# A change to a kernel

A Trainium2 kernel in raw Bass. Each change is traced through the code before it is run; then its result is given, and at the end why.

## The inputs

From the reference program:

~~~python
D_MODEL = 2048
BATCH = 1
SEQ = 256
DEPTH = 1
PLE_DIM = 256
A_HEADS = 16
A_KV_GROUPS = 4
A_REP = A_HEADS // A_KV_GROUPS
HEAD_DIM = 64
A_WIDTH = A_HEADS * HEAD_DIM
A_KV_WIDTH = A_KV_GROUPS * HEAD_DIM
CMP_LEN = 32
CMP_STRIDE = 16
CMP_RATIO = CMP_LEN // CMP_STRIDE
SEL_BLOCK = 64
SEL_TOP_N = 16
WINDOW = 512
Q_BLOCK = 128
FORCE_BONUS = 1000.0
B_WIDTH = D_MODEL // 2
B_GROUPS = 8
B_GROUP_DIM = B_WIDTH // B_GROUPS
B_CHUNK = 128
N_BRANCHES = 2
NEG = -1e30
EPS = 1e-6
IN_SPLITS = [A_WIDTH,
             6 * A_KV_WIDTH,
             3 * A_HEADS,
             A_WIDTH,
             2 * B_WIDTH,
             B_WIDTH,
             N_BRANCHES * D_MODEL]
IN_WIDTH = int(sum(IN_SPLITS))
SPLIT_IDX = [int(c) for c in np.cumsum(IN_SPLITS)[:-1]]
DEPTH_2 = 2
N_META = 16
GRID_W = 64
EPS_2 = 1e-5
N_EVEN = (DEPTH_2 + 1) // 2
N_ODD = DEPTH_2 // 2
SSD_HEAD_DIM = 64
SSD_WIDTH = D_MODEL
SSD_HEADS = SSD_WIDTH // SSD_HEAD_DIM
SSD_GROUPS = 8
SSD_STATE = 128
def setup_inputs(seed=0):
    out = dict(first_inputs(seed))
    for name, value in second_inputs(seed + 1).items():
        if name != "x":
            out[name + "_2"] = value
    return out
def setup_inputs(seed=0):
    import zlib
    import numpy as np
    out = dict(_drawn_inputs(seed))
    spreads = {}
    factors = {'cmp_pe_k': 8.0,
     'cmp_w1_k': 3.673,
     'cmp_w2_k': 3.627,
     'cmp_pe_v': 5.703,
     'ln_v_g': 7.526,
     'ln_v_b': 8.0,
     'sgu_b': 4.974,
     'e_norm_g_2': 3.155,
     'e_conv_b_2': 3.18,
     'e_ssd_norm_g_2': 4.87,
     'e_dw_b_2': 7.323,
     'e_ln_g_2': 8.0,
     'e_ln_b_2': 8.0,
     'o_norm_g_2': 8.0,
     'o_rpb_2': 8.0,
     'final_norm_g_2': 22.166,
     'e_D_2': 37.911}
    for name, (base, spread) in spreads.items():
        noise = np.random.default_rng([zlib.crc32(name.encode()), seed]).standard_normal(out[name].shape)
        drawn = base * np.exp(spread * noise) if base else spread * noise
        out[name] = __import__('jax').numpy.asarray(drawn.astype(out[name].dtype))
    for name, factor in factors.items():
        out[name] = (out[name] * factor).astype(out[name].dtype)
    return out
~~~

## The kernel

This version passes the check below. Parts that the changes do not touch are left out, as marked.

~~~python
from contextlib import ExitStack
import concourse.bass as bass
from concourse import mybir
F = mybir.dt.float32
R = mybir.dt.float32r
ALU = mybir.AluOpType
ACT = mybir.ActivationFunctionType
AX = mybir.AxisListType
ds = bass.ds
P = 128
D = 2048
DT = D // P
S1 = 256
META = 16
T2 = S1 + META
HD = 64
NEG = -1e30
UNITS = 32
HEADS, GROUPS = 16, 4
CMP_LEN, CMP_STRIDE = 32, 16
# ... lines 21 to 23 left out
BW = 1024
BG = 8
EPS1 = 1e-6
SH, SG, SN = 32, 8, 128
K5, K31 = 5, 31
EPS2 = 1e-5
GRID = 64
KH, KWIN = 4, 16
C_GATE = AW + 6 * GROUPS * HD
C_ZA = C_GATE + 3 * HEADS
C_UV = C_ZA + AW
C_ZB = C_UV + 2 * BW
C_MERGE = C_ZB + BW
E_Z, E_XS, E_BC, E_DT = 0, D, 2 * D, 3 * D
# ... lines 38 to 45 stand in the diff
NROW = R_META + META
CH = 2048
RING = 4
SEED = 3
_STREAMS = [("kvc", 1, 4, 2), ("qa", 1, 4, 2), ("qb", 1, 4, 2), ("kvs", 1, 4, 2), ("gate", 0, 1, 1), ("kvw", 1, 4, 2), ("zuz", 8, 32, 16),
# ... lines 51 to 57 left out
        self.name, self.its, self.chunks, self.pairs, self.c0, self.p0 = name, its, chunks, pairs, c0, p0
        self.end = c0 + chunks
        self.ppi = pairs // its if its else pairs
ST = {}
_c = _p = 0
for _n, _i, _k, _q in _STREAMS:
    ST[_n] = Stream(_n, _i, _k, _q, _c, _p)
# ... lines 65 to 70 left out
_SPLITS = [("h1", 4), ("p", 1), ("oa1", 4), ("ob1", 4), ("merged", 4), ("x1", 4), ("h2", 4), ("ya", 4),
           ("yb", 4), ("h3", 4), ("o3", 4)]
SPL = {}
_g = 0
# ... lines 75 to 81 stand in the diff
    for _h in range(2):
        _who = LO_ENGINE.get(_n, "dve")
# ... lines 84 to 87 left out
TMPC = {"gg": 0, "z2": 8}
# ... lines 89 to 91 left out
    def do(self, ins):
        ins.then_inc(self.sem, 1)
        self.n += 1
    def sync(self, back=0):
        self.eng.wait_ge(self.sem, self.n - back)
def build(nc, A, out):
    with ExitStack() as ctx:
# ... lines 99 to 101 left out
        def S(name):
            if name not in sems:
                sems[name] = ctx.enter_context(nc.semaphore(name))
            return sems[name]
# ... lines 106 to 108 left out
        MH = sb("op_hi", [P, DT, T2], R)
        ML = sb("op_lo", [P, DT, T2], R)
        RES = sb("residual", [P, DT, T2])
        PC = sb("param_cols", [P, DT, NROW])
        ident = sb("ident", [P, P])
# ... lines 114 to 116 left out
        rstd = sb("rstd", [P, T2])
        ms = sb("ms", [P, T2])
        slopes = sb("slopes", [P, HEADS])
        nslopes = sb("nslopes", [P, HEADS])
        gates = sb("gates", [P, 2, 3 * HEADS])
        small = sb("small", [P, 64])
        Dcol = sb("d_cols", [P, DT])
        AN = 20352
        arena = sb("arena", [P, AN])
        ps = ctx.enter_context(nc.psum_tensor("ps", [P, 8, 512], F))
        def ar(off, *dims):
            n = 1
            for d in dims:
                n *= d
            assert off + n <= AN, (off, dims)
            v = arena[:, off:off + n]
            if len(dims) == 1:
                return v
            names = "abcd"[:len(dims)]
# ... lines 136 to 142 stand in the diff
        KX = ar(6144, 4, S1)
        SOb = ar(9856, 2, 2, S1)
# ... lines 145 to 147 left out
        W1 = [ar(6144, CMP_LEN, P), ar(10240, CMP_LEN, P)]
        W2 = [ar(5120, P), ar(5248, P)]
        peT = ar(5376, 2, CMP_LEN)
# ... lines 151 to 175 left out
        GA = ar(2048, 16, S1)
# ... lines 177 to 183 left out
        XBC = ar(4352, 32, T2)
# ... lines 185 to 210 left out
        YRS = ar(19444, T2)
# ... lines 212 to 226 left out
        bias_dram = nc.dram_tensor("bias_by_column", [SH, GRID, 7, GRID], F, kind="Internal").ap()
        cum_dram = nc.dram_tensor("cum_rows", [2 * SH, T2], F, kind="Internal").ap()
# ... lines 229 to 251 left out
        acc_free = S("acc_free")
        src_ready, mh_ready, ml_ready = S("src_ready"), S("mh_ready"), S("ml_ready")
# ... lines 254 to 300 left out
        def halves(eng, kind, c):
            for n in range(2):
                if kind == "act":
                    split_hi(eng, c, n)
                else:
                    split_lo(eng, kind, c, n)
# ... lines 307 to 321 left out
        def multiply(pe, s, i, n, NT, off=0, tile0=0, need=None):
# ... lines 323 to 344 left out
        def stream_pe(pe, name, NT=S1, off=0, tile0=0, need=None, lo=0, hi=None):
            s = ST[name]
            for i in range(lo, s.chunks if hi is None else hi):
                for n in range(2):
                    multiply(pe, s, i, n, NT, off, tile0, need)
# ... lines 350 to 367 left out
        def split_op_act(act, name, src, hi, per, free_at=0, only=None):
            g0, n = SPL[name]
            if free_at:
                act.wait_ge(half_done, 2 * free_at)
            for g in range(n) if only is None else [only]:
                act.wait_ge(src_ready, g0 + g + 1)
                nc.scalar.activation(hi(g), src(g), ACT.Copy).then_inc(mh_ready, 1)
        def split_op_dve(dve, name, src, hi, lo, g):
# ... lines 376 to 386 stand in the diff
                if by_group is not None:
                    act.wait_ge(by_group, g + 1)
                if e or g >= 2:
                    act.wait_ge(norm_sqfree, 4 * e + g - 1)
                nc.scalar.activation(SQX[:, g % 2, :, 0:NT], src(g), ACT.Square).then_inc(norm_sq, 1)
            act.wait_ge(norm_ms, e + 1)
            nc.scalar.activation(rstd[:, 0:NT], ms[:, 0:NT], ACT.Sqrt).then_inc(norm_rt, 1)
        def norm_pe(pe, name, NT, bank=4):
            e = NORM[name]
            for g in range(4):
                pe.wait_ge(norm_half, 4 * e + g + 1)
                for t in range(2):
                    mm = nc.tensor.matmul(ps[:, bank, 0:NT], ones[:, :], SQX[:, g % 2, t, 0:NT],
                                          start=(g == 0 and t == 0), stop=(g == 3 and t == 1))
                mm.then_inc(norm_sqfree, 1)
        def norm_dve(dve, v, name, NT, eps, bank=4, width=D):
            e = NORM[name]
            for g in range(4):
                dve.wait_ge(norm_sq, 4 * e + g + 1)
                nc.vector.tensor_tensor(SQX[:, g % 2, 0:2, 0:NT], SQX[:, g % 2, 0:2, 0:NT], SQX[:, g % 2, 2:4, 0:NT],
                                        ALU.add).then_inc(norm_half, 1)
            dve.wait_ge(norm_sqfree, 4 * e + 4)
            nc.vector.tensor_scalar(ms[:, 0:NT], ps[:, bank, 0:NT], 1.0 / width, eps, ALU.mult,
                                    ALU.add).then_inc(norm_ms, 1)
            dve.wait_ge(norm_rt, e + 1)
            v.do(nc.vector.reciprocal(rstd[:, 0:NT], rstd[:, 0:NT]))
            v.sync()
        def apply_dve(dve, v, name, src, row, NT, off=0, dst=None):
            g0, _ = SPL[name]
            at = (lambda g: SQX[:, g % 2, :, 0:NT]) if dst is None else dst
            for g in range(5):
                if g < 4:
                    if g >= 2 and dst is None:
                        dve.wait_ge(ml_ready, g0 + g - 1)
                    for t in range(4):
                        ins = nc.vector.scalar_tensor_tensor(
                            out=at(g)[:, t, :], in0=src(g)[:, t, :], scalar=PC[:, 4 * g + t, row:row + 1],
                            in1=rstd[:, 0:NT], op0=ALU.mult, op1=ALU.mult)
                    ins.then_inc(src_ready, 1)
                if g >= 1:
                    split_op_dve(dve, name, at, op(MH, NT), op(ML, NT), g - 1)
        sq_done, sq_used, sq_total = S("sq_done"), S("sq_used"), S("sq_total")
        def hi_scaled(act, name, src, row, g, free_at):
# ... lines 430 to 435 left out
            ins.then_inc(mh_ready, 1)
        def lo_scaled(dve, name, src, row, g):
            g0, _ = SPL[name]
            dve.wait_ge(mh_ready, g0 + g + 1)
            for t in range(4 * g, 4 * g + 4):
                x = src(t)
                NT = x.shape[-1]
                ins = nc.vector.scalar_tensor_tensor(out=ML[:, t, 0:NT], in0=x, scalar=PC[:, t, row:row + 1],
                                                     in1=MH[:, t, 0:NT].bitcast(F), op0=ALU.mult, op1=ALU.subtract)
            ins.then_inc(ml_ready, 1)
        def square_pair(act, e, j, src):
            if j >= 3:
                act.wait_ge(sq_used, 7 * e + j - 2)
            nc.scalar.activation(SQZ[:, 0 if j == 0 else 1 + j % 2, :, 0:src.shape[-1]], src, ACT.Square).then_inc(sq_done, 1)
        def sum_pair(dve, e, j, NT):
# ... lines 451 to 453 left out
            nc.vector.tensor_tensor(SQZ[:, 0, :, 0:NT], SQZ[:, 0, :, 0:NT], SQZ[:, 1 + j % 2, :, 0:NT], ALU.add).then_inc(sq_used, 1)
# ... lines 455 to 457 left out
                mm = nc.tensor.matmul(ps[:, bank, 0:NT], ones[:, :], SQZ[:, 0, k, 0:NT], start=(k == 0), stop=(k == 1))
            mm.then_inc(sq_total, 1)
# ... lines 460 to 479 stand in the diff
            load_chunk(sp_eng, s, 0, raw[s.c0 % RING][:, 0:DT * 48].rearrange("p (t n) -> p t n", t=DT),
                       W_in[:, :, C_GATE:C_ZA])
# ... lines 482 to 499 left out
            def load_rows(G):
                for hp in range(2):
                    sp_eng.wait_ge(S("rows_used"), G * 4 + (2 * hp - 2 + SEED))
                    src = bass.AP(cum_dram.tensor, G * (4 * T2) + hp * 2 * T2,
# ... lines 504 to 508 left out
            def load_bias(H):
                e = H % 6
                sp_eng.wait_ge(S("bias_used"), max(0, 2 * (H // 2) - 4) + SEED)
                for r in range(2):
                    row = KH - 1 - r
                    src = bass.AP(bias_dram.tensor, H * (GRID * 7 * GRID) + row * GRID,
# ... lines 515 to 535 left out
        def _(pool):
            g = Steps(pool, S("pool_step"))
            def side(name):
                stream_side(pool, "pool", name)
            def one(name, chunks=1):
                for i in range(chunks):
                    halves(pool, "pool", ST[name].c0 + i + 2)
            def diag(t, cmp, step):
                nc.gpsimd.affine_select(out=t[:, :], in_=ones[:, :], compare_op=cmp, fill=0.0, base=0,
                                        pattern=[[step, P]], channel_multiplier=-step).then_inc(S("consts_ready"), 1)
            g.do(nc.gpsimd.memset(ones[:, :], 1.0))
            g.sync()
# ... lines 548 to 571 stand in the diff
            g.do(nc.gpsimd.iota(dmi[:, 0:P], pattern=[[-1, P]], base=0, channel_multiplier=1))
            g.do(nc.gpsimd.iota(dmi[:, P:384], pattern=[[-1, S1]], base=P, channel_multiplier=1))
# ... lines 574 to 592 left out
            pool.sem_inc(S("masks_ready"), 1)
            pool.wait_ge(S("hid_summed"), 2)
            for half in range(2):
                ins = nc.gpsimd.memset(VCB[half], 0.0)
            ins.then_inc(S("vcb_zeroed"), 1)
            side("qb")
# ... lines 599 to 604 stand in the diff
            for n in ("upa", "upb", "out1", "pgate", "gv"):
                side(n)
            one("dt")
            for n in ("gg", "xs", "bc", "zb2", "z2", "oa", "ob", "v"):
                side(n)
            pool.wait_ge(S("bias_stored"), 7 * 16)
            pool.wait_ge(ml_ready, sum(SPL["h3"]))
# ... lines 612 to 623 left out
            pool.sem_inc(S("bias_used"), SEED)
# ... lines 625 to 633 left out
        def _(act):
            a = Steps(act, S("act_step"))
            def side(name, evac=None, **kw):
                stream_side(act, "act", name, evac, **kw)
# ... lines 638 to 647 left out
            def via_tmp(fn, name, NT):
                def evac(j, par):
                    if TMPC[name] + j >= 2:
# ... lines 651 to 682 stand in the diff
            side("qb", copy_to(qkvT[:, 4:8], ACT.Copy, S1, scale=HD ** -0.5))
            silu_hidden(1)
            side("kvs", copy_to(qkvT[:, 12:16], ACT.Copy, S1))
# ... lines 686 to 691 left out
            for h in range(HEADS):
                r = NC * (h % 8)
                nc.scalar.dma_start(VCB[h // 8][r:r + NC, (h % 8) * HD:(h % 8 + 1) * HD],
                                    VCN[0:NC, (h // 4) * HD:(h // 4 + 1) * HD]).then_inc(S("vcb_landed"), 16)
            act.wait_ge(S("cmp_shifted"), 1)
            nc.scalar.activation(Pc, Pc, ACT.Exp).then_inc(S("cmp_exp"), 1)
            def kvw_extra(i):
                if i == 2:
                    act.wait_ge(S("pct_psum"), 1)
                    nc.scalar.activation(PcT[0:120], ps[0:120, 6, :].rearrange("p (a b n) -> p a b n", a=2, b=2),
                                         ACT.Copy).then_inc(S("pct_ready"), 1)
# ... lines 703 to 709 left out
            def attn_exp(U):
                b, n = U % 2, P * (U % 4 // 2 + 1)
                act.wait_ge(S("a_negmax"), U + 1)
                for h in range(2):
                    ins = nc.scalar.activation(SOb[:, b, h, 0:n], SOb[:, b, h, 0:n], ACT.Exp, bias=small[:, 2 * b + h:2 * b + h + 1],
                                               accum_out=small[:, 8 + 2 * b + h:9 + 2 * b + h])
# ... lines 716 to 731 left out
            nc.scalar.dma_start(WS, A["sgu_w"][0].rearrange("g t s -> t g s")).then_inc(S("ws_landed"), 16)
# ... lines 733 to 736 left out
            for m in range(mg.chunks):
# ... lines 738 to 741 left out
                if m % 2 == 1:
# ... lines 743 to 745 left out
                    nc.scalar.activation(dst, ps[:, pairof((mg.p0 + j) % 2), 0:S1],
                                         ACT.Copy if j < 8 else ACT.Sigmoid).then_inc(acc_free, 1)
# ... lines 748 to 753 left out
                if m == 3:
                    nc.scalar.activation(ZB, ZB, ACT.Silu).then_inc(S("zb_silu"), 1)
# ... lines 756 to 763 stand in the diff
                if m == 9:
                    for i in range(4):
                        act.wait_ge(S("vn_psum"), i + 1)
                        nc.scalar.activation(VN[:, i // 2, 4 * (i % 2):4 * (i % 2) + 4, :],
                                             ps[:, 4 + i, :].rearrange("p (a n) -> p a n", a=4), ACT.Copy).then_inc(S("vn_ready"), 1)
# ... lines 769 to 773 left out
            for i in range(2):
                for j in range(4 * i, 4 * i + 4):
                    act.wait_ge(S("ple_psum"), j + 1)
                    nc.scalar.activation(PLEb[:, 2 * j:2 * j + 2, :], ps[:, pairof((s.p0 + j) % 2), 0:S1], ACT.Copy).then_inc(acc_free, 1)
# ... lines 778 to 823 left out
            for half in range(2):
                bc = XBC[:, 16 + 8 * half:24 + 8 * half, :]
# ... lines 826 to 857 left out
            nc.scalar.dma_start(TAB[0:SH, :, 48:48 + 31], A["o_rpb_2"][0][:, KH:KH + 7, :]).then_inc(S("tab_landed"), 16)
            def ya_square(j):
                act.wait_ge(S("tmp_used"), TMPC["z2"] + j + 1)
# ... lines 861 to 873 left out
            ya_hi(3, ST["z2"].end)
# ... lines 875 to 877 left out
            for row in range(7):
                nc.scalar.dma_start(bias_dram[:, :, row, :], bass.AP(tab_dram.tensor, row * P + GRID - 1,
                                                                     [[7 * P, SH], [-1, GRID], [1, GRID]])).then_inc(S("bias_stored"), 16)
# ... lines 881 to 888 stand in the diff
                        act.wait_ge(norm_sqfree, 4 * cf + g - 1)
                        nc.scalar.activation(SQX[:, g % 2, :, :], op(GU, T2)(g), ACT.Square).then_inc(norm_sq, 1)
                if i == 5:
                    act.wait_ge(norm_ms, cf + 1)
                    nc.scalar.activation(rstd[:, :], ms[:, :], ACT.Sqrt).then_inc(norm_rt, 1)
# ... lines 894 to 921 left out
            def vo_copies(tq):
                for kt in range(3):
                    i = 3 * tq + kt
                    act.wait_ge(S("vo_psum"), i + 1)
                    n = P if kt < 2 else META
                    nc.scalar.activation(VO[0:n, kt, 512 * tq:512 * tq + 512], ps[0:n, 4 + i % 4, :],
# ... lines 928 to 935 stand in the diff
            kq, z3 = ST["kq"], ST["z3"]
            def soft_exp(U):
                b = U % 2
                act.wait_ge(S("n_negmax"), U + 1)
                for e in range(2):
                    ins = nc.scalar.activation(SO[:, b, e, :], SO[:, b, e, :], ACT.Exp, bias=small[:, 16 + 2 * b + e:17 + 2 * b + e],
                                               accum_out=small[:, 20 + 2 * b + e:21 + 2 * b + e])
                ins.then_inc(S("n_exp"), 1)
            def pt_copies(U):
# ... lines 945 to 947 left out
                nc.scalar.activation(PT2[0:META], ps[0:META, 7, 0:S1].rearrange("p (e n) -> p e n", e=2), ACT.Copy).then_inc(S("n_pt"), 1)
# ... lines 949 to 978 left out
        def _(dve):
            v = Steps(dve, S("dve_step"))
            V = nc.vector
            def side(name, evac=None, **kw):
                stream_side(dve, "dve", name, evac, **kw)
            def one(name, chunks=1):
                for i in range(chunks):
                    halves(dve, "dve", ST[name].c0 + i + 2)
            def tl(j, base=0):
                return slice(base + 2 * j, base + 2 * j + 2)
            v.do(V.memset(small[:, :], 0.0))
# ... lines 990 to 1009 stand in the diff
                    dve.wait_ge(S("hid_summed"), 1)
                for half in range(2):
                    src = qkvT[:, 8 + 2 * j + half, :]
# ... lines 1013 to 1024 stand in the diff
                for half in range(2):
                    ins = V.tensor_scalar(KCD[HD * half:HD * (half + 1), gg, :],
                                          ps[o:o + HD, 5, NC * (gg // 2):NC * (gg // 2 + 1)], 1.0, None, ALU.mult)
# ... lines 1028 to 1043 left out
            V.tensor_tensor(Pc3, Pc3, cmx.unsqueeze(2).to_broadcast([P, 32, NC]), ALU.subtract).then_inc(S("cmp_shifted"), 1)
            def swap_halves(br, t):
                src = qkvT[:, 12 + 4 * br + t, :]
                V.tensor_copy(KX[0:HD, 2 * br + t, :], src[HD:P])
                V.tensor_copy(KX[HD:P, 2 * br + t, :], src[0:HD]).then_inc(S("kx_ready"), 1)
# ... lines 1049 to 1072 left out
            def attn_soft(U):
# ... lines 1074 to 1077 left out
                for h in range(2):
                    H = 2 * (U // 4) + h
# ... lines 1080 to 1084 left out
            def attn_norm(U):
                b, qb, branch = U % 2, U % 4 // 2, U % 2
# ... lines 1087 to 1095 left out
            def attn_take(U):
                i, qb = U // 4, U % 4 // 2
                dve.wait_ge(S("a_pv"), U + 1)
                at = P * (U % 4 // 2)
                V.tensor_copy(OA[:, i, P * qb:P * qb + P], ps[:, 7, at:at + P]).then_inc(S("a_acc"), 1)
# ... lines 1101 to 1111 left out
            for m in range(mg.chunks):
# ... lines 1113 to 1118 left out
                if m == 2:
                    dve.wait_ge(S("v_sum"), 1)
                    v.do(V.tensor_scalar(ms[:, 0:S1], ps[:, 4, 0:S1], 1.0 / BW, None, ALU.mult))
                    v.sync()
# ... lines 1123 to 1131 stand in the diff
                    for t in range(8):
                        v.do(V.scalar_tensor_tensor(out=Vv[:, t, :], in0=Vv[:, t, :], scalar=PC[:, t, R_LNV:R_LNV + 1],
                                                    in1=rstd[:, 0:S1], op0=ALU.mult, op1=ALU.mult))
# ... lines 1135 to 1138 left out
                if m == 8:
                    v.sync()
                    for t in range(8):
                        V.tensor_scalar(Vv[:, t, :], Vv[:, t, :], PC[:, 8 + t, R_LNV:R_LNV + 1], None, ALU.add).then_inc(S("v_normed"), 1)
# ... lines 1143 to 1169 left out
            def up_a(j, par):
                g_ = GA[:, tl(j), :]
# ... lines 1172 to 1282 left out
            def conv31(tile, part):
# ... lines 1284 to 1296 left out
                for n in range(cuts[part], cuts[part + 1]):
                    d = taps[n] - mid
                    lo, hi = max(0, -d), T2 - max(0, d)
# ... lines 1300 to 1322 left out
            def conv5(name, half):
                def evac(j, par):
# ... lines 1325 to 1330 left out
                    for tap in (0, 1, 3, 4):
                        d = tap - 2
                        lo, hi = max(0, -d), T2 - max(0, d)
# ... lines 1334 to 1343 left out
            side("xs", conv5("xs", 0), extra=conv_tile(4))
# ... lines 1345 to 1349 left out
            side("bc", conv5("bc", 1), extra=conv_tile(8))
# ... lines 1351 to 1383 left out
            for it in range(SG // 2):
                for gg in range(2):
# ... lines 1386 to 1388 left out
                    def masked_cb(cols):
                        for d, st, lo, hi, at in cols:
                            n = P if st < 2 else META
                            dlo, dn = P * st, n
                            src = ps[0:n, (6, 7, 5)[st], :]
# ... lines 1394 to 1418 left out
            def z2_times(j, par):
                times(XS, "z2", T2)(j, par)
                if j % 2 == 1:
                    dve.wait_ge(S("tmp_used"), TMPC["z2"] + j + 1)
                    dve.sem_inc(src_ready, 1)
# ... lines 1424 to 1429 left out
            side("z2", z2_times, extra=conv_tile(12), pre=z2_pre)
# ... lines 1431 to 1433 left out
            ya_lo(3)
            v.sync()
# ... lines 1436 to 1443 stand in the diff
                V.tensor_tensor(YT, ps[:, pairof(par), 0:T2], YRS.unsqueeze(1).to_broadcast([P, 2, T2]), ALU.mult).then_inc(acc_free, 1)
                dve.wait_ge(acc_free, ST["oa"].p0 + j + 1)
                r = RES[:, tl(j), 0:T2]
                v.do(V.tensor_tensor(r, r, YT, ALU.add))
                v.sync()
            cf = NORM["cf"]
            def cf_half(g):
                dve.wait_ge(norm_sq, 4 * cf + g + 1)
                V.tensor_tensor(SQX[:, g % 2, 0:2, :], SQX[:, g % 2, 0:2, :], SQX[:, g % 2, 2:4, :],
                                ALU.add).then_inc(norm_half, 1)
            def cf_steps(i):
# ... lines 1455 to 1460 left out
                if i in (1, 2):
                    for gq in (2 * i - 2, 2 * i - 1):
                        gu = op(GU, T2)(gq)
                        V.tensor_tensor(gu, gu, ms[:, :].unsqueeze(1).to_broadcast([P, 4, T2]), ALU.subtract).then_inc(S("cf_centred"), 1)
# ... lines 1465 to 1498 left out
            def ob_add(j, par):
                add_res(T2)(j, par)
                if j % 2 == 1:
                    dve.wait_ge(acc_free, ST["ob"].p0 + j + 1)
                    dve.sem_inc(src_ready, 1)
# ... lines 1504 to 1512 left out
            h3_lo(2)
            h3_lo(3)
# ... lines 1515 to 1522 stand in the diff
                V.scalar_tensor_tensor(out=dst[:, tl(j), 0:NT], in0=ps[:, pairof(p % 2), 0:NT], scalar=by,
                                       in1=rstd[:, off:off + NT].unsqueeze(1).to_broadcast([P, 2, NT]),
# ... lines 1525 to 1527 left out
            side("v", v_evac, extra=odd_scale)
# ... lines 1529 to 1539 left out
            def soft(U):
# ... lines 1541 to 1545 left out
                V.tensor_tensor(SO[:, b], BIAS[:, p:p + 2, qt, :], ps[:, 4:6, 0:T2], ALU.add).then_inc(S("bias_used"), 1)
# ... lines 1547 to 1574 left out
            def gate_o(i):
# ... lines 1576 to 1578 left out
                if i % 2 == 1:
                    dve.wait_ge(S("o_gated"), i + 1)
                    dve.sem_inc(src_ready, 1)
# ... lines 1582 to 1596 left out
            dve.sem_inc(S("odd_done"), 8)
            norm_dve(dve, v, "fin2", S1, EPS2)
            for t in range(DT):
                V.scalar_tensor_tensor(out=XF[:, t, :], in0=RES[:, t, META:T2], scalar=PC[:, t, R_FNORM:R_FNORM + 1],
                                       in1=rstd[:, 0:S1], op0=ALU.mult, op1=ALU.mult).then_inc(S("xf_ready"), 1)
            for i in range(8):
                dve.wait_ge(S("out_psum"), i + 1)
                V.tensor_copy(onat[:, i % 2, 512 * (i // 2):512 * (i // 2) + 512], ps[:, 4 + i % 4, :]).then_inc(S("out_ready"), 1)
        @block.tensor
# ... lines 1606 to 1637 stand in the diff
            T.matmul(ps[:, 5, 0:2 * NC], W2[0], hid.rearrange("p a n -> p (a n)"), start=True, stop=True).then_inc(S("kc_psum"), 1)
            hidden(1)
            stream_pe(pe, "kvs")
            pe.wait_ge(S("hid_ready"), 2)
            pe.wait_ge(S("kcd_ready"), 1)
            for a_ in range(2):
# ... lines 1644 to 1677 left out
            def a_scores(U):
                i, qb, branch = U // 4, U % 4 // 2, U % 2
# ... lines 1680 to 1690 left out
            def a_sums(U):
                i, qb, branch = U // 4, U % 4 // 2, U % 2
# ... lines 1693 to 1709 left out
            for U in range(UNITS):
                b, blocks = U % 2, U % 4 // 2 + 1
# ... lines 1712 to 1845 left out
            cf = NORM["cf"]
# ... lines 1847 to 1952 left out
~~~

## The check

Each version is built for the chip and then run in the instruction-level simulator with its race detector on. The run must end, and the outputs must be finite and agree with the reference within bounds. A version can fail by a data race, a semaphore race, a deadlock, NaN or inf, wrong values, a read of memory that it has not written, or a refusal by the build. The simulator fills memory that was never written with NaN and refuses most reads of bytes that still belong to an earlier tile.

## Change 1, to the kernel above

~~~diff
--- before.py
+++ after.py
@@ -38,8 +38,8 @@
 E_ZB = E_DT + 2 * SH
 E_GV = E_ZB + D
 E_GG = E_GV + D
-(R_NORM, R_FINAL, R_ENORM, R_SSD, R_ONORM, R_FNORM, R_LNG, R_LNB, R_DWB, R_LNV) = range(10)
-R_DW = 10
+(R_FINAL, R_ENORM, R_SSD, R_ONORM, R_FNORM, R_LNG, R_LNB, R_DWB, R_LNV) = range(9)
+R_DW = 9
 R_CW = R_DW + K31
 R_CB = R_CW + 2 * K5
 R_META = R_CB + 2
@@ -75,7 +75,7 @@
 for _n, _k in _SPLITS:
     SPL[_n] = (_g, _k)
     _g += _k
-LO_ENGINE = {"gg": "pool", "xs": "pool", "bc": "pool", "z2": "pool"}
+LO_ENGINE = {"kvc": "pool", "gg": "pool", "xs": "pool", "bc": "pool", "z2": "pool"}
 LO = []
 _done = {"dve": 0, "pool": 0}
 for _n in STREAM_OF:
@@ -136,7 +136,9 @@
             kw = {names[i]: dims[i] for i in range(len(dims))}
             return v.rearrange(f"p ({' '.join(names)}) -> p {' '.join(names)}", **kw)
         SQX = ar(16724, 2, 4, T2)
-        xnat = ar(0, 2, D)
+        xnat = ar(14336, 2, D)
+        hnat = ar(0, 2, D)
+        NGB = RES[:, 0:8, 0:S1]
         PR = ar(11392, D)
         qkvT = ar(0, 20, S1)
         Vn = ar(5120, 2, 2, S1)
@@ -376,11 +378,14 @@
             g0, n = SPL[name]
             dve.wait_ge(mh_ready, g0 + g + 1)
             nc.vector.tensor_tensor(lo(g), src(g), hi(g).bitcast(F), ALU.subtract).then_inc(ml_ready, 1)
+        def h1_psum(g):
+            b = 4 + 2 * (g % 2)
+            return ps[:, b:b + 2, :].rearrange("p b (a n) -> p (b a) n", a=2)
         def op(t, NT, n=4, tile0=0, off=0):
             return lambda g: t[:, tile0 + n * g:tile0 + n * (g + 1), off:off + NT]
         norm_sq, norm_sqfree = S("norm_sq"), S("norm_sqfree")
         norm_half, norm_ms, norm_rt = S("norm_half"), S("norm_ms"), S("norm_rt")
-        NORM = {n: i for i, n in enumerate(["h1", "fin1", "h2", "cf", "fin2"])}
+        NORM = {n: i for i, n in enumerate(["fin1", "h2", "cf", "fin2"])}
         def norm_act(act, name, src, NT, by_group=None):
             e = NORM[name]
             for g in range(4):
@@ -460,20 +465,8 @@
         block = ctx.enter_context(nc.Block())
         @block.sync
         def _(sp_eng):
-            nc.sync.dma_start(xnat, A["x"][0].rearrange("(t p) n -> p t n", p=P)).then_inc(S("x_landed"), 16)
-            rows = [("norm_g", R_NORM), ("e_norm_g_2", R_ENORM), ("e_ssd_norm_g_2", R_SSD),
-                    ("o_norm_g_2", R_ONORM), ("e_ln_g_2", R_LNG), ("e_ln_b_2", R_LNB), ("e_dw_b_2", R_DWB)]
-            srcs = [(A[n], r, 1) for n, r in rows]
-            srcs += [(A["final_g"].rearrange("(a n) -> a n", a=1), R_FINAL, 1),
-                     (A["final_norm_g_2"].rearrange("(a n) -> a n", a=1), R_FNORM, 1),
-                     (A["e_dw_w_2"][0], R_DW, K31),
-                     (A["e_conv_w_2"][0].rearrange("k (h n) -> (k h) n", h=2), R_CW, 2 * K5),
-                     (A["e_conv_b_2"].rearrange("a (h n) -> (a h) n", h=2), R_CB, 2),
-                     (A["meta_tokens_2"], R_META, META)]
-            for src, r, n in srcs:
-                nc.sync.dma_start(PR[r:r + n, :], src).then_inc(S("params_landed"), 16)
-            nc.sync.dma_start(PR[R_LNV:R_LNV + 1, 0:BW], A["ln_v_g"]).then_inc(S("params_landed"), 16)
-            nc.sync.dma_start(PR[R_LNV:R_LNV + 1, BW:D], A["ln_v_b"]).then_inc(S("params_landed"), 16)
+            for tt in range(2):
+                nc.sync.dma_start(xnat[:, tt], A["x"][0, P * tt:P * tt + P, :]).then_inc(S(f"x_landed_{tt}"), 16)
             for n in ("kvc", "qa", "qb", "kvs"):
                 load_stream(sp_eng, n)
             s = ST["gate"]
@@ -548,24 +541,43 @@
             diag(ident, ALU.is_equal, 1)
             diag(triF, ALU.is_ge, 1)
             diag(triB, ALU.is_ge, -1)
+            rows = [("e_norm_g_2", R_ENORM), ("e_ssd_norm_g_2", R_SSD),
+                    ("o_norm_g_2", R_ONORM), ("e_ln_g_2", R_LNG), ("e_ln_b_2", R_LNB), ("e_dw_b_2", R_DWB)]
+            srcs = [(A[n], r, 1) for n, r in rows]
+            srcs += [(A["final_g"].rearrange("(a n) -> a n", a=1), R_FINAL, 1),
+                     (A["final_norm_g_2"].rearrange("(a n) -> a n", a=1), R_FNORM, 1),
+                     (A["e_dw_w_2"][0], R_DW, K31),
+                     (A["e_conv_w_2"][0].rearrange("k (h n) -> (k h) n", h=2), R_CW, 2 * K5),
+                     (A["e_conv_b_2"].rearrange("a (h n) -> (a h) n", h=2), R_CB, 2),
+                     (A["meta_tokens_2"], R_META, META)]
+            for src, r, n in srcs:
+                nc.gpsimd.dma_start(PR[r:r + n, :], src).then_inc(S("params_landed"), 16)
+            nc.gpsimd.dma_start(PR[R_LNV:R_LNV + 1, 0:BW], A["ln_v_g"]).then_inc(S("params_landed"), 16)
+            nc.gpsimd.dma_start(PR[R_LNV:R_LNV + 1, BW:D], A["ln_v_b"]).then_inc(S("params_landed"), 16)
+            halves(pool, "pool", 0)
+            halves(pool, "pool", 1)
+            side("kvc")
             for h in range(HEADS):
                 sl = 2.0 ** (-8.0 * (h + 1) / HEADS)
                 nc.gpsimd.memset(slopes[:, h:h + 1], sl)
-                ins = nc.gpsimd.memset(nslopes[:, h:h + 1], -sl)
-            ins.then_inc(S("slopes_ready"), 1)
-            def zero_w1(j):
+                nc.gpsimd.memset(nslopes[:, h:h + 1], -sl)
+            def load_w1(j):
+                nm = "kv"[j]
                 g.do(nc.gpsimd.memset(W1[j], 0.0))
                 g.do(nc.gpsimd.memset(W2[j], 0.0))
                 g.sync()
-                pool.sem_inc(S("w1_zeroed"), 1)
-            zero_w1(0)
-            halves(pool, "pool", 0)
-            halves(pool, "pool", 1)
+                for half in range(2):
+                    o = slice(HD * half, HD * (half + 1))
+                    nc.gpsimd.dma_start(W1[j][o, :, HD * half:HD * (half + 1)],
+                                        A[f"cmp_w1_{nm}"][0].rearrange("l d e -> d l e")).then_inc(S(f"w1_landed_{nm}"), 16)
+                    nc.gpsimd.dma_start(W2[j][o, HD * half:HD * (half + 1)], A[f"cmp_w2_{nm}"][0]).then_inc(S(f"w1_landed_{nm}"), 16)
+                    nc.gpsimd.dma_start(peT[o, j, :], A[f"cmp_pe_{nm}"][0].rearrange("l d -> d l"),
+                                        allow_slow_non_contiguous=True).then_inc(S(f"w1_landed_{nm}"), 16)
+            load_w1(0)
             pool.wait_ge(S("pc_ready"), 4)
-            zero_w1(1)
-            side("kvc")
+            load_w1(1)
             side("qa")
-            pool.wait_ge(ml_ready, sum(SPL["h1"]))
+            pool.wait_ge(S("xT_copied"), 8)
             dci = dc_i.bitcast(mybir.dt.int32).rearrange("p (a n) -> p a n", a=2)
             g.do(nc.gpsimd.iota(dci, pattern=[[P, 2], [-CMP_STRIDE, NC]], base=-(CMP_LEN - 1), channel_multiplier=1))
             dmi = DMi.bitcast(mybir.dt.int32)
@@ -599,6 +611,9 @@
             side("kvs")
             one("gate")
             side("kvw")
+            for half in range(2):
+                src = bass.AP(A["e_D_2"].tensor, half, [[0, HD], [2, DT]])
+                nc.gpsimd.dma_start(Dcol[HD * half:HD * (half + 1), :], src, allow_slow_non_contiguous=True).then_inc(S("d_landed"), 16)
             for n in ("zuz", "merge"):
                 side(n)
             one("ple", 2)
@@ -651,32 +666,24 @@
                         act.wait_ge(S("tmp_used"), TMPC[name] + j - 1)
                     nc.scalar.activation(TMP[:, par, :, 0:NT], ps[:, pairof(par), 0:NT], fn).then_inc(acc_free, 1)
                 return evac
-            for half in range(2):
-                src = bass.AP(A["e_D_2"].tensor, half, [[0, HD], [2, DT]])
-                nc.scalar.dma_start(Dcol[HD * half:HD * (half + 1), :], src, allow_slow_non_contiguous=True).then_inc(S("d_landed"), 16)
+            nc.scalar.dma_start(NGB, bass.AP(A["norm_g"].tensor, 0, [[0, P], [S1, 8], [1, S1]])).then_inc(S("norm_g_landed"), 16)
+            for tt in range(2):
+                act.wait_ge(S(f"x_landed_{tt}"), 16)
+                nc.scalar.activation(hnat[:, tt], xnat[:, tt], ACT.Square, accum_out=ms[:, tt:tt + 1]).then_inc(S("x_squared"), 1)
+                act.wait_ge(S("factor_ms"), tt + 1)
+                nc.scalar.activation(rstd[:, tt:tt + 1], ms[:, 2 + tt:3 + tt], ACT.Sqrt).then_inc(S("factor_rt"), 1)
             halves(act, "act", 0)
-            halves(act, "act", 1)
-            def load_w1(j):
-                act.wait_ge(S("w1_zeroed"), j + 1)
-                nm = "kv"[j]
-                for half in range(2):
-                    o = slice(HD * half, HD * (half + 1))
-                    nc.scalar.dma_start(W1[j][o, :, HD * half:HD * (half + 1)],
-                                        A[f"cmp_w1_{nm}"][0].rearrange("l d e -> d l e")).then_inc(S(f"w1_landed_{nm}"), 16)
-                    nc.scalar.dma_start(W2[j][o, HD * half:HD * (half + 1)], A[f"cmp_w2_{nm}"][0]).then_inc(S(f"w1_landed_{nm}"), 16)
-                    nc.scalar.dma_start(peT[o, j, :], A[f"cmp_pe_{nm}"][0].rearrange("l d -> d l"),
-                                        allow_slow_non_contiguous=True).then_inc(S(f"w1_landed_{nm}"), 16)
             def silu_hidden(j):
                 act.wait_ge(S("hid_summed"), j + 1)
                 if j:
                     act.wait_ge(S("kc_psum"), 1)
                 nc.scalar.activation(hid, ps[:, 4, 0:2 * NC].rearrange("p (a n) -> p a n", a=2),
                                      ACT.Silu).then_inc(S("hid_ready"), 1)
-            act.wait_ge(S("xT_copied"), 8)
-            norm_act(act, "h1", op(RES, S1, off=META), S1)
-            split_op_act(act, "h1", lambda gg: SQX[:, gg % 2, :, 0:S1], op(MH, S1), 4)
-            load_w1(0)
-            load_w1(1)
+            for g_ in range(4):
+                if g_ == 2:
+                    halves(act, "act", 1)
+                act.wait_ge(S("h1_psum"), g_ + 1)
+                nc.scalar.activation(op(MH, S1)(g_), h1_psum(g_), ACT.Copy).then_inc(mh_ready, 1)
             side("kvc", copy_to(qkvT[:, 8:12], ACT.Copy, S1))
             side("qa", copy_to(qkvT[:, 0:4], ACT.Copy, S1, scale=HD ** -0.5))
             silu_hidden(0)
@@ -756,8 +763,8 @@
                     act.wait_ge(S("v_centred"), 1)
                     nc.scalar.activation(SQv, Vv, ACT.Square).then_inc(S("v_sq"), 1)
                 if m == 5:
-                    act.wait_ge(S("v_ms"), 1)
-                    nc.scalar.activation(rstd[:, 0:S1], ms[:, 0:S1], ACT.Sqrt).then_inc(S("v_rt"), 1)
+                    act.wait_ge(S("factor_ms"), 3)
+                    nc.scalar.activation(rstd[:, 0:S1], ms[:, 0:S1], ACT.Sqrt).then_inc(S("factor_rt"), 1)
                 if m == 6:
                     act.wait_ge(S("wst_psum"), 2)
                     nc.scalar.dma_start(pnat, A["p"][0, 0].rearrange("(t p) n -> p t n", p=P)).then_inc(S("p_landed"), 16)
@@ -881,8 +888,8 @@
             cf = NORM["cf"]
             def cf_steps(i):
                 if i == 0:
-                    act.wait_ge(S("ya_ms"), 1)
-                    nc.scalar.activation(YRS, YRS, ACT.Sqrt).then_inc(S("ya_rt"), 1)
+                    act.wait_ge(S("factor_ms"), 4)
+                    nc.scalar.activation(YRS, YRS, ACT.Sqrt).then_inc(S("factor_rt"), 1)
                 if i in (1, 3):
                     for g in (i - 1, i):
                         act.wait_ge(S("cf_centred"), g + 1)
@@ -928,8 +935,8 @@
                                          ACT.Copy).then_inc(S("vo_ready"), 1)
             def v_extra(i):
                 if i == 0:
-                    act.wait_ge(S("h3_ms"), 1)
-                    nc.scalar.activation(rstd[:, :], ms[:, :], ACT.Sqrt).then_inc(S("h3_rt"), 1)
+                    act.wait_ge(S("factor_ms"), 5)
+                    nc.scalar.activation(rstd[:, :], ms[:, :], ACT.Sqrt).then_inc(S("factor_rt"), 1)
                 if i in (4, 8, 12):
                     vo_copies(i // 4 - 1)
             side("v", extra=v_extra)
@@ -990,20 +997,46 @@
             v.sync()
             for n in ("n_acc", "rows_used"):
                 dve.sem_inc(S(n), SEED)
-            halves(dve, "dve", 0)
-            halves(dve, "dve", 1)
-            for i in range(8):
-                dve.wait_ge(S("xT_psum"), i + 1)
-                V.tensor_copy(RES[:, 2 * i:2 * i + 2, META:T2],
-                              ps[:, 4 + i % 4, :].rearrange("p (a n) -> p a n", a=2)).then_inc(S("xT_copied"), 1)
-            for i in range(4):
-                dve.wait_ge(S("pc_psum"), i + 1)
-                V.tensor_copy(PC[:, 4 * i:4 * i + 4, :],
-                              ps[:, 4 + i, 0:4 * NROW].rearrange("p (a n) -> p a n", a=4)).then_inc(S("pc_ready"), 1)
-            dve.wait_ge(S("pc_ready"), 4)
-            V.tensor_copy(RES[:, :, 0:META], PC[:, :, R_META:NROW]).then_inc(S("meta_ready"), 1)
-            norm_dve(dve, v, "h1", S1, EPS1)
-            apply_dve(dve, v, "h1", op(RES, S1, off=META), R_NORM, S1)
+            def h1_scale(tt, g_):
+                ins = V.scalar_tensor_tensor(out=hnat[:, tt, 512 * g_:512 * g_ + 512].rearrange("p (a n) -> p a n", a=2),
+                                       in0=xnat[:, tt, 512 * g_:512 * g_ + 512].rearrange("p (a n) -> p a n", a=2),
+                                       scalar=rstd[:, 2 + tt:3 + tt], in1=NGB[:, 2 * g_:2 * g_ + 2, :],
+                                       op0=ALU.mult, op1=ALU.mult)
+                if tt:
+                    ins.then_inc(src_ready, 1)
+            def h1_lo(g_):
+                dve.wait_ge(mh_ready, g_ + 1)
+                V.tensor_tensor(op(ML, S1)(g_), h1_psum(g_), op(MH, S1)(g_).bitcast(F), ALU.subtract).then_inc(ml_ready, 1)
+            for tt in range(2):
+                dve.wait_ge(S("x_squared"), tt + 1)
+                V.tensor_scalar(ms[:, 2 + tt:3 + tt], ms[:, tt:tt + 1], 1.0 / D, EPS1, ALU.mult, ALU.add).then_inc(S("factor_ms"), 1)
+                dve.wait_ge(S("factor_rt"), tt + 1)
+                v.do(V.reciprocal(rstd[:, 2 + tt:3 + tt], rstd[:, tt:tt + 1]))
+                v.sync()
+                if tt == 0:
+                    dve.wait_ge(S("norm_g_landed"), 16)
+                    for g_ in range(4):
+                        h1_scale(0, g_)
+            h1_scale(1, 0)
+            h1_scale(1, 1)
+            h1_lo(0)
+            h1_scale(1, 2)
+            h1_lo(1)
+            h1_scale(1, 3)
+            h1_lo(2)
+            h1_lo(3)
+            def raw_x(i):
+                for k in {1: range(0, 4), 2: range(4, 8)}.get(i, ()):
+                    dve.wait_ge(S("xT_psum"), k + 1)
+                    V.tensor_copy(RES[:, 2 * k:2 * k + 2, META:T2],
+                                  ps[:, 4 + k % 4, :].rearrange("p (a n) -> p a n", a=2)).then_inc(S("xT_copied"), 1)
+                if i == 3:
+                    for k in range(4):
+                        dve.wait_ge(S("pc_psum"), k + 1)
+                        V.tensor_copy(PC[:, 4 * k:4 * k + 4, :],
+                                      ps[:, 4 + k, 0:4 * NROW].rearrange("p (a n) -> p a n", a=4)).then_inc(S("pc_ready"), 1)
+                    dve.wait_ge(S("pc_ready"), 4)
+                    V.tensor_copy(RES[:, :, 0:META], PC[:, :, R_META:NROW])
             def blocks(j):
                 dve.wait_ge(S(f"w1_landed_{'kv'[j]}"), 96)
                 if j:
@@ -1013,12 +1046,16 @@
                     win = bass.AP(src.tensor, src.offset, [src.ap[0], [CMP_STRIDE, NC], [1, CMP_LEN]])
                     ins = V.tensor_tensor(KB[:, half], win, peT[:, j:j + 1, :].to_broadcast([P, NC, CMP_LEN]), ALU.add)
                 ins.then_inc(S("kb_ready"), 1)
-            side("kvc")
-            dve.wait_ge(acc_free, ST["qa"].p0)
-            blocks(0)
-            side("qa")
-            blocks(1)
-            side("qb")
+            def key_blocks(i):
+                if i == 2:
+                    dve.wait_ge(acc_free, ST["qa"].p0)
+                    blocks(0)
+            def value_blocks(i):
+                if i == 0:
+                    blocks(1)
+            side("kvc", extra=raw_x)
+            side("qa", extra=key_blocks)
+            side("qb", extra=value_blocks)
             dve.wait_ge(S("kc_psum"), 1)
             for gg in range(GROUPS):
                 o = HD * (gg % 2)
@@ -1123,9 +1160,9 @@
                     V.tensor_tensor(Vv, Vv, ms[:, 0:S1].unsqueeze(1).to_broadcast([P, 8, S1]), ALU.subtract).then_inc(S("v_centred"), 1)
                 if m == 4:
                     dve.wait_ge(S("v_var"), 1)
-                    V.tensor_scalar(ms[:, 0:S1], ps[:, 5, 0:S1], 1.0 / BW, EPS1, ALU.mult, ALU.add).then_inc(S("v_ms"), 1)
+                    V.tensor_scalar(ms[:, 0:S1], ps[:, 5, 0:S1], 1.0 / BW, EPS1, ALU.mult, ALU.add).then_inc(S("factor_ms"), 1)
                 if m == 5:
-                    dve.wait_ge(S("v_rt"), 1)
+                    dve.wait_ge(S("factor_rt"), 3)
                     v.do(V.reciprocal(rstd[:, 0:S1], rstd[:, 0:S1]))
                 if m == 6:
                     v.sync()
@@ -1436,8 +1473,8 @@
             dve.sem_inc(S("conv31_done"), 1)
             def ya_scale():
                 dve.wait_ge(sq_total, 1)
-                V.tensor_scalar(YRS, ps[:, 4, 0:T2], 1.0 / D, EPS2, ALU.mult, ALU.add).then_inc(S("ya_ms"), 1)
-                dve.wait_ge(S("ya_rt"), 1)
+                V.tensor_scalar(YRS, ps[:, 4, 0:T2], 1.0 / D, EPS2, ALU.mult, ALU.add).then_inc(S("factor_ms"), 1)
+                dve.wait_ge(S("factor_rt"), 4)
                 v.do(V.reciprocal(YRS, YRS))
                 v.sync()
             def oa_add(j, par):
@@ -1515,8 +1552,8 @@
             def odd_scale(i):
                 if i == 0:
                     dve.wait_ge(sq_total, 2)
-                    V.tensor_scalar(ms[:, :], ps[:, 4, 0:T2], 1.0 / D, EPS2, ALU.mult, ALU.add).then_inc(S("h3_ms"), 1)
-                    dve.wait_ge(S("h3_rt"), 1)
+                    V.tensor_scalar(ms[:, :], ps[:, 4, 0:T2], 1.0 / D, EPS2, ALU.mult, ALU.add).then_inc(S("factor_ms"), 1)
+                    dve.wait_ge(S("factor_rt"), 5)
                     v.do(V.reciprocal(rstd[:, :], rstd[:, :]))
                     v.sync()
             def scaled(dst, j, p, off, NT, by=1.0):
@@ -1606,32 +1643,42 @@
         def _(pe):
             T = nc.tensor
             pe.wait_ge(S("consts_ready"), 3)
-            pe.wait_ge(S("x_landed"), 16)
-            for i in range(8):
-                if i >= 4:
-                    pe.wait_ge(S("xT_copied"), i - 3)
-                for k in range(2):
+            for g in range(4):
+                pe.wait_ge(src_ready, g + 1)
+                if g >= 2:
+                    pe.wait_ge(ml_ready, g - 1)
+                for k in range(4):
                     for tt in range(2):
-                        mm = T.transpose(ps[:, 4 + i % 4, 256 * k + P * tt:256 * k + P * tt + P],
-                                         xnat[:, tt, (2 * i + k) * P:(2 * i + k + 1) * P], ident[:, :])
-                mm.then_inc(S("xT_psum"), 1)
-            pe.wait_ge(S("params_landed"), 15 * 16)
-            for i in range(4):
-                pe.wait_ge(S("xT_copied"), 5 + i)
-                for k in range(4):
-                    mm = T.transpose(ps[:, 4 + i, NROW * k:NROW * (k + 1)], PR[0:NROW, (4 * i + k) * P:(4 * i + k + 1) * P],
-                                     ident[0:NROW, 0:NROW])
-                mm.then_inc(S("pc_psum"), 1)
-            pe.wait_ge(S("pc_ready"), 4)
-            norm_pe(pe, "h1", S1)
+                        mm = T.transpose(h1_psum(g)[:, k, P * tt:P * tt + P], hnat[:, tt, (4 * g + k) * P:(4 * g + k + 1) * P], ident[:, :])
+                mm.then_inc(S("h1_psum"), 1)
+            def raw_x(i):
+                for k in {1: range(0, 4), 2: range(4, 8)}.get(i, ()):
+                    if k >= 4:
+                        pe.wait_ge(S("xT_copied"), k - 3)
+                    for a_ in range(2):
+                        for tt in range(2):
+                            mm = T.transpose(ps[:, 4 + k % 4, 256 * a_ + P * tt:256 * a_ + P * tt + P],
+                                             xnat[:, tt, (2 * k + a_) * P:(2 * k + a_ + 1) * P], ident[:, :])
+                    mm.then_inc(S("xT_psum"), 1)
+                if i == 3:
+                    pe.wait_ge(S("params_landed"), 14 * 16)
+                    for k in range(4):
+                        pe.wait_ge(S("xT_copied"), 5 + k)
+                        for a_ in range(4):
+                            mm = T.transpose(ps[:, 4 + k, NROW * a_:NROW * (a_ + 1)], PR[0:NROW, (4 * k + a_) * P:(4 * k + a_ + 1) * P],
+                                             ident[0:NROW, 0:NROW])
+                        mm.then_inc(S("pc_psum"), 1)
             def hidden(j):
                 pe.wait_ge(S("kb_ready"), j + 1)
                 for l in range(CMP_LEN):
                     mm = T.matmul(ps[:, 4, 0:2 * NC].rearrange("p (a n) -> p a n", a=2), W1[j][:, l, :], KB[:, :, :, l],
                                   start=(l == 0), stop=(l == CMP_LEN - 1))
                 mm.then_inc(S("hid_summed"), 1)
-            stream_pe(pe, "kvc", need="h1")
+            for i in range(4):
+                stream_pe(pe, "kvc", need="h1", lo=i, hi=i + 1)
+                raw_x(i)
             stream_pe(pe, "qa")
+            pe.wait_ge(S("pc_ready"), 4)
             hidden(0)
             stream_pe(pe, "qb")
             pe.wait_ge(S("hid_ready"), 1)
~~~

### Trace

1. Hunks in order.
- Row constants: R_NORM goes, so R_DW is 9 and NROW shrinks by one.
- LO_ENGINE: the low halves of kvc move from DVE to Pool.
- Arena: `xnat` moves to 14336, `hnat` takes 0, and `NGB` is a view of RES.
- `h1_psum(g)` is a view of banks 4-5 or 6-7; NORM loses "h1".
- Sync: x arrives in two DMAs (x_landed_0/1); the parameter DMAs leave this queue.
- Pool: parameter DMAs, kvc halves, slopes without slopes_ready, W1/W2/peT loads, and an xT_copied wait in place of ml_ready. Dcol loads come later.
- ACT: NGB load, squares, square roots, copies into MH. The v/ya/h3 pairs become factor_ms/factor_rt.
- DVE: natural-layout norm, `h1_lo`, `raw_x` inside kvc, block building inside qa/qb; meta_ready goes.
- PE: transposes of hnat, then raw x transposes between kvc chunks and parameter transposes after the last one.

2. Parameter rows. NROW = 9 + 31 + 10 + 2 + 16 = 68. The writes to PR are six row DMAs, final_g, final_norm, dw, cw, cb and meta (12 in all), plus two halves of R_LNV, which makes 14. PE waits `14 * 16`, the full total. Every row 0..67 has a writer before `PR[0:NROW...]` is read. 4*68 = 272 floats fit one 512-float bank. The only printed reader of R_NORM was the removed apply_dve call.

3. Arena overlaps.
- hnat is 0..4096, PR 11392..13440, xnat 14336..18432. W1[0] is 6144..10240, W1[1] 10240..14336, W2/peT 5120..5440. AN is 20352.
- Does W1[1] destroy PR? Yes by address, but Pool runs `pool.wait_ge(S("pc_ready"), 4)` before `load_w1(1)`, and those increments follow the PE transposes of PR.
- W1[0] and W2[0] touch neither hnat nor PR nor xnat.
- qkvT (0..5120) covers hnat. Its first write is the kvc evacuation, after matmuls that follow all hnat transposes in PE program order; the Trainium skill's TensorE page says matmuls complete in that order.
- SQX overlaps xnat from 16724, but norm h1 and its apply step no longer use SQX.
- dc_i and DMi have left-out addresses. Their first write now waits `xT_copied` 8, after every raw-x transpose and well after the h1 reads.

4. Norm chain, tt=0.
- ACT waits x_landed_0 at 16, squares xnat[:,0] into hnat[:,0], accumulates into ms[:,0] and raises x_squared to 1.
- DVE writes ms[:,2] and raises factor_ms to 1. ACT writes rstd[:,0] and raises factor_rt to 1. DVE writes rstd[:,2] and `v.sync()` covers the scalar read.
- DVE waits norm_g_landed 16, then overwrites hnat[:,0], whose square is complete.
- For tt=1 the columns are 1 and 3 with counts 2 and 2, disjoint from the first set. ACT squaring hnat[:,1] while DVE scales hnat[:,0] touches different bytes.
- Later factor counts are 3 (v), 4 (ya), 5 (h3). Each has one ms producer on DVE and one rt producer on ACT, so the thresholds match.

5. NGB. The source [[0,P],[256,8],[1,256]] spans 2048 values per partition, and RES[:,0:8,0:256] holds as many. `NGB[:, 2*g_:2*g_+2]` matches columns 512*g_..+512. RES is next written by DVE in raw_x, after h1_lo(3). That waits mh_ready 4, which descends from the last h1_scale, so the NGB reads are over. Columns 0:16 are later overwritten with meta rows.

6. h1 transposes. hnat[:,0] groups precede the synced reciprocal, and src_ready g+1 comes from `h1_scale(1, g)`. PE g=0 fills banks 4-5 and g=1 fills 6-7. g=2 waits ml_ready 1, g=3 waits ml_ready 2. ACT reads the banks first, and DVE waits mh_ready g+1 before reading them, so no two engines meet there. h1_lo has one PSUM tensor input and one SBUF input, which is legal. h1_scale has both tensor inputs starting at partition 0. src_ready, mh_ready and ml_ready each rise by 4, as SPL says. DVE issues h1_scale(1,0) and (1,1) before h1_lo(0), so there is no cycle.

7. Can raw_x on PE overwrite h1 banks still being read? At i=1, k=0..3 writes banks 4..7 with no wait of its own. h1 groups 2 and 3 must have left them, that is ml_ready 4. The order must come from `stream_pe(pe, "kvc", need="h1", lo=i, hi=i+1)` for i=0 and 1. The body of multiply is left out. If a chunk carried only K-tiles 4i..4i+3, chunk 1 could finish at ml_ready 2 and the banks would race. Printed evidence on the layout: merge evacuates a pair at each `m % 2 == 1`, so a pair completes every two chunks. Its full contraction of 16 tiles lies in those two chunks, which requires all four h1 groups by the end of chunk 1. That ordering covers the writes, and raw_x starting at i=1 fits it. The inference is not proved by a printed wait.

8. Remaining raw_x trips. At i=2, k=4..7 waits xT_copied 1..4, whose banks match. At i=3, parameter bank 4+k waits xT_copied 5+k. DVE waits xT_psum k+1 and pc_psum k+1. hidden(0) writes bank 4 after `pe.wait_ge(S("pc_ready"), 4)`. No bank is reused early.

9. Deadlock search.
- DVE kvc side does lookahead chunks 4 and 5, since kvc's own are Pool's. At i=1 it waits for PE after chunk 1, which needs Pool lows 0 and 1 and ACT highs 0 and 1.
- ACT does `halves(act, "act", 1)` before copy 2, and Pool has no W1 prerequisite before kvc.
- PE raw_x(2) waits only for copies made in DVE raw_x(1); chunk 3 then follows.
- Pool loads W1[0] after kvc; DVE wants w1_landed_k only at qa i=2. Each load raises its semaphore by 6*16 = 96.
- blocks(1) at qb i=0 waits hid_summed 1. PE gives that after qa, whose last lows DVE has already produced. No cycle appears.

10. Removed signals. w1_zeroed loses its increment and its wait together, and g.sync orders memset before DMA on Pool. ya_ms, ya_rt, h3_ms, h3_rt, v_ms and v_rt are replaced at both ends. slopes_ready and meta_ready lose increments; no wait on either is printed or removed. A wait in left-out lines would hang. Slopes still precede later synced Pool steps and masks_ready. d_landed keeps two increments of 16 under its name, from Pool.

11. NORM renumbering. fin1 becomes 0, so ACT skips waits for g<2, and no earlier norm uses SQX. h2, cf and fin2 use `NORM[...]` on the printed sides, so counts shift together.

12. Forecast: a pass. The riskiest access is PE raw_x(1) writing banks 4..7. What closes it is the need="h1" streaming of chunks 0 and 1 together with two chunks per pair. Residual risk is that inference, then a hidden wait on slopes_ready or meta_ready.

Verdict before the run: it passes the check (chance of passing: 77 in 100).

### Result

The version passed the check. It also gave the right result on a Trainium2 chip.

## Why change 1 passed

A near version failed with a semaphore race:

~~~text
SemaphoreRace: Activation (I-1374) waits for semaphore $120 x_landed >= 16, which can be met by SP (I-52) (incremented it to 16) and also by SP (I-53) (incremented it to 32): on hardware the wait may pass after either.
~~~

From that version to this one:

~~~diff
--- before.py
+++ after.py
@@ -467,5 +467,5 @@
         def _(sp_eng):
             for tt in range(2):
-                nc.sync.dma_start(xnat[:, tt], A["x"][0, P * tt:P * tt + P, :]).then_inc(S("x_landed"), 16)
+                nc.sync.dma_start(xnat[:, tt], A["x"][0, P * tt:P * tt + P, :]).then_inc(S(f"x_landed_{tt}"), 16)
             for n in ("kvc", "qa", "qb", "kvs"):
                 load_stream(sp_eng, n)
@@ -669,5 +669,5 @@
             nc.scalar.dma_start(NGB, bass.AP(A["norm_g"].tensor, 0, [[0, P], [S1, 8], [1, S1]])).then_inc(S("norm_g_landed"), 16)
             for tt in range(2):
-                act.wait_ge(S("x_landed"), 16 * tt + 16)
+                act.wait_ge(S(f"x_landed_{tt}"), 16)
                 nc.scalar.activation(hnat[:, tt], xnat[:, tt], ACT.Square, accum_out=ms[:, tt:tt + 1]).then_inc(S("x_squared"), 1)
                 act.wait_ge(S("factor_ms"), tt + 1)
~~~

The easiest place to break is the split load of x. Two DMAs leave the SP queue back to back, and ACT squares tile 0 while tile 1 may still be in flight. This version gives each its own count: `.then_inc(S(f"x_landed_{tt}"), 16)` and `act.wait_ge(S(f"x_landed_{tt}"), 16)`. Each wait can be met only by the DMA that writes the `xnat[:, tt]` read next.

In the near version both DMAs raised `x_landed`, and ACT waited for `16 * tt + 16`. The message names that first wait: `x_landed >= 16` can be met by SP I-52 or by SP I-53. The Trainium skill's page on DMA states the same hazard: a DMA's engines finish independently, so early completions of a later DMA can fill the count before the earlier one has landed. The deciding rule comes from the message and that page. A wait for the full total stays sound, as with `14 * 16` on `params_landed`.

PE's raw-x transposes read `xnat` without a landing wait of their own. They follow the h1 transposes in PE's program, whose `src_ready` waits descend from both `x_squared` increments, and so from both landings.

The trace in hindsight. The forecast was right. Step 4 covered the decisive wait, "ACT waits x_landed_0 at 16", but never said why two names are needed; step 12 ranked another access as riskiest. Recounted: 12 + 2 parameter DMAs make 14, NROW is 68, and a W1 load gives 6 × 16 = 96. Step 7 rested on the left-out body of `multiply` and guessed the chunk layout from the merge stream. Step 9 rested on the left-out stream helpers, and step 10 left open hidden waits on `slopes_ready` and `meta_ready`. The pass settles those for this build: no such wait hung and the detector reported no race on banks 4 to 7. It does not prove the guessed layout. The chip result was also right.

To carry over. When one DMA is split into several that are in flight together and a consumer starts after the first, check that each intermediate wait has its own semaphore; a shared one is sound only for a wait on the full total, or where each increment that the wait does not count is ordered after the wait or after the increments that it counts.
